# A change to a kernel

A Trainium2 kernel in Tile. Each change is traced through the code before it is run; then its result is given, and at the end why.

## The inputs

From the reference program:

~~~python
D_MODEL = 1024
BATCH = 1
SEQ = 1024
DEPTH = 2
N_EVEN = (DEPTH + 1) // 2
N_ODD = DEPTH // 2
ALPHA = (2 * DEPTH) ** 0.25
BETA = (8 * DEPTH) ** -0.25
LN_EPS = 1e-5
SC_WIDTH = D_MODEL
SC_KERNEL = 3
SSM_INNER = D_MODEL
SSM_HEADDIM = 64
SSM_HEADS = SSM_INNER // SSM_HEADDIM
SSM_GROUPS = 2
SSM_STATE = 128
SSM_CONV = 4
SSM_CHUNK = 128
SSM_XBC = SSM_INNER + 2 * SSM_GROUPS * SSM_STATE
MIX0_IN = 3 * SC_WIDTH + SSM_INNER + SSM_XBC + SSM_HEADS
MIX0_OUT = SC_WIDTH + SSM_INNER
FOX_HEADS = 16
FOX_HEADDIM = D_MODEL // FOX_HEADS
FOX_WIDTH = FOX_HEADS * FOX_HEADDIM
FOX_IN = 3 * FOX_WIDTH + FOX_HEADS
FOX_BLOCK = 128
D_FF = 2816
FFN_KERNEL = 3
kernel_name = 'hybrid_sconv_ssd_fox_deepnorm'
~~~

The reference program's inputs, by name, type and shape:

~~~text
x: float32 [1, 1024, 1024]
sc_ssm_w_in: float32 [1, 1024, 5648]
sc_conv_w: float32 [1, 3, 1024]
ssm_conv_w: float32 [1, 4, 1536]
ssm_conv_b: float32 [1, 1536]
ssm_dt_bias: float32 [1, 16]
ssm_a_log: float32 [1, 16]
ssm_d: float32 [1, 16]
ssm_norm_g: float32 [1, 1024]
sc_ssm_w_out: float32 [1, 2048, 1024]
fox_w_in: float32 [1, 1024, 3088]
fox_b_f: float32 [1, 16]
fox_w_out: float32 [1, 1024, 1024]
ffn_w_up: float32 [2, 1024, 5632]
ffn_conv_w: float32 [2, 3, 5632]
ffn_conv_b: float32 [2, 5632]
ffn_w_down: float32 [2, 2816, 1024]
ln_mix_g: float32 [2, 1024]
ln_mix_b: float32 [2, 1024]
ln_ffn_g: float32 [2, 1024]
ln_ffn_b: float32 [2, 1024]
~~~

## The kernel

This version passes the check below. Parts that the changes do not touch are left out, as marked.

~~~python
import math
from contextlib import ExitStack
from itertools import chain
import concourse.bass as bass
import concourse.tile as tile
from concourse import mybir
from concourse._compat import with_exitstack
from concourse.masks import make_identity
F32 = mybir.dt.float32
F32R = mybir.dt.float32r
BF16 = mybir.dt.bfloat16
AF = mybir.ActivationFunctionType
# ... lines 13 to 15 left out
P = 128
L = 1024
D = 1024
NT = L // P
KD = D // P
NH = 16
DFF = 2816
NFF = DFF // P
ALPHA = 4.0 ** 0.25
EPS = 1e-5
MASKED = 1e38
LAG, VLAG = 2, 4
# ... lines 28 to 33 stand in the diff
        pool = lambda name, **k: ctx.enter_context(tc.tile_pool(name=name, **k))
        self.const = pool("const", bufs=1)
        self.xp = pool("xT", bufs=1)
        self.wp = pool("w", bufs=1)
        self.ps = pool("ps", bufs=1, space=PSUM)
        self.mm_next, self.after = 0, []
        self.low_engine = self.nc.vector
        self.dr = pool("dr", bufs=1, space=DRAM)
        self.small = pool("small", bufs=4)
        self.consts()
    def mm_ps(self):
        n, self.mm_next = self.mm_next, (self.mm_next + 1) % 3
        return self.ps.tile([P, L], F32, tag=f"mm{n}", name="mm")
    def sm_ps(self):
        return self.ps.tile([P, 512], F32, tag="sm", name="sm", bufs=2)
    def consts(self):
        nc, c, io = self.nc, self.const, self.io
        self.ident = c.tile([P, P], F32, name="ident")
        make_identity(nc, self.ident)
# ... lines 53 to 60 left out
    def params(self):
        nc, c, io = self.nc, self.const, self.io
        def load(name, shape, src):
# ... lines 64 to 66 left out
        self.ffn_cw = load("ffn_cw", [P, 2, 44, 3], io["ffn_conv_w"])
        self.ffn_cb = load("ffn_cb", [P, 2, 44], io["ffn_conv_b"])
# ... lines 69 to 77 left out
    def split(self, high, low, src, engine=None):
        self.nc.scalar.copy(high, src)
        (engine or self.nc.vector).tensor_sub(low, src, high.bitcast(F32))
    def raw(self, src):
        t = self.wp.tile([P, D], F32, tag="wraw", name="wraw", bufs=2)
        self.nc.sync.dma_start(t, src)
        return t
    def weight(self, src, into=None):
        h, l = into or [self.wp.tile([P, D], F32R, tag=t, name=t, bufs=2) for t in ("wh", "wl")]
        self.split(h, l, self.raw(src), self.low_engine)
        return h, l
    def pair(self, pool, tag, bufs):
        return [pool.tile([P, D], F32R, tag=tag + x, name=tag + x, bufs=bufs) for x in "hl"]
    def new_xT(self):
        self.xh = self.xp.tile([P, KD, L], F32R, tag="xh", name="xh")
        self.xl = self.xp.tile([P, KD, L], F32R, tag="xl", name="xl")
        self.fresh = 2
    def project(self, *srcs):
        nc = self.nc
        ws = [src if isinstance(src, (tuple, list)) else self.weight(src) for src in srcs]
        ps = [self.mm_ps() for _ in srcs]
        steps = [(half, k, t, n) for k in range(KD) for t in range(len(srcs)) for n in range(3) for half in range(2)]
        if self.fresh > 0:
            self.fresh -= len(srcs)
            steps.sort(key=lambda s: s[0])
        for half, k, t, n in steps:
            if half:
                while self.after:
                    self.after.pop(0)()
            h, l = ws[t]
            w, x = ((h, self.xh), (h, self.xl), (l, self.xh))[n]
            hs = slice(half * 512, half * 512 + 512)
            nc.tensor.matmul(ps[t][:, hs], lhsT=w[:, k * P:(k + 1) * P], rhs=x[:, k, hs],
                             start=(k == 0 and n == 0), stop=(k == KD - 1 and n == 2))
        return ps if len(srcs) > 1 else ps[0]
    def conv(self, out, ps, w, bias=None):
        nc = self.nc
        K = w.shape[-1]
        if bias is None:
            nc.scalar.activation(out, ps, AF.Copy, scale=w[:, K - 1:K])
        else:
            nc.scalar.activation(out, ps, AF.Identity, scale=w[:, K - 1:K], bias=bias)
# ... lines 120 to 129 stand in the diff
            for js in (range(n - late), range(n - late, n)):
                for i in block:
                    for j in js:
                        (yh, yl), (wh, wl) = ys[j], ws[j]
                        for m, (y, w) in enumerate(((yh, wh), (yh, wl), (yl, wh))):
                            for hs in (slice(0, 512), slice(512, D)):
                                nc.tensor.matmul(ps[i][:, hs], lhsT=y[:, i * P:(i + 1) * P], rhs=w[:, hs],
                                                 start=(j == 0 and m == 0), stop=(j == n - 1 and m == 2))
            while len(after) > XLAG - 1:
                after.pop(0)()
            after += [then for then in [evac(i, ps[i]) for i in block] if then]
    def log1p_exp_neg_abs(self, x, tmp):
        nc, V = self.nc, self.nc.vector
# ... lines 143 to 150 left out
        for c in (15, 13, 11, 9, 7, 5, 3):
            V.scalar_tensor_tensor(out=p, in0=p, scalar=1.0 / c, in1=z, op0=ALU.add, op1=ALU.mult)
        V.scalar_tensor_tensor(out=p, in0=p, scalar=1.0, in1=d, op0=ALU.add, op1=ALU.mult)
        return p
    def inv_sqrt(self, out, var, n):
        v = self.small.tile([P, n], F32, tag="isq", name="isq")
        self.nc.vector.tensor_scalar_add(v, var, EPS)
        self.nc.gpsimd.tensor_tensor(out, v, self.nhalf[:, :n], op=ALU.pow)
    def thin_weight(self, src, into):
        nc = self.nc
        raw = self.wp.tile([P, KD, P], F32, tag="wraw", name="wraw", bufs=2)
        nc.gpsimd.memset(raw, 0.0)
        nc.sync.dma_start(raw[:, :, :NH], src)
        self.split(*into, raw.rearrange("p k c -> p (k c)"))
        return into
    def token_major_16(self, ps, t):
        nc = self.nc
        nc.scalar.copy(t[:NH], ps[:NH])
        tp = self.sm_ps()
        for i in range(NT):
            nc.tensor.transpose(tp[:, i * NH:(i + 1) * NH], t[:NH, i * P:(i + 1) * P], self.ident[:NH, :NH])
        return tp
    def ln_params(self, pool, g, b, tag=None):
        t = [pool.tile([P, D], F32, name=n, **(dict(tag=tag, bufs=2) if tag else {})) for n in ("lng", "lnb")]
        for x, src in zip(t, (g, b)):
            self.nc.sync.dma_start(x, src.broadcast_to([P, D]))
        return t
    def layer_norm(self, r, ps, rsum, lg, lb, spare=None):
        nc, V = self.nc, self.nc.vector
        t = lambda name: self.small.tile([P, 1], F32, tag=name, name=name)
        nm, sq, rs = t("nm"), t("sq"), t("rs")
        V.tensor_scalar_mul(nm, rsum, -1.0 / D)
        squares, y = (ps, r) if spare is None else (spare, ps)
        nc.scalar.activation(squares, r, AF.Square, bias=nm, accum_out=sq)
        V.scalar_tensor_tensor(out=y, in0=r, scalar=nm, in1=lg, op0=ALU.add, op1=ALU.mult)
        V.tensor_scalar(sq, sq, 1.0 / D, EPS, op0=ALU.mult, op1=ALU.add)
        nc.gpsimd.tensor_tensor(rs, sq, self.nhalf[:, :1], op=ALU.pow)
        V.scalar_tensor_tensor(out=r, in0=y, scalar=rs, in1=lb, op0=ALU.mult, op1=ALU.add)
    def to_xT(self, i, r):
        nc = self.nc
        ts = slice(i * P, (i + 1) * P)
        for q in range(2):
            ps = self.sm_ps()
            for k in range(4):
                nc.tensor.transpose(ps[:, k * P:(k + 1) * P], r[:, (4 * q + k) * P:(4 * q + k + 1) * P], self.ident)
            ks = slice(4 * q, 4 * q + 4)
            self.split(self.xh[:, ks, ts], self.xl[:, ks, ts], ps.rearrange("p (k t) -> p k t", k=4))
    def ffn(self, layer, r, last):
        nc, tc, io = self.nc, self.tc, self.io
        xh, xl = self.xh, self.xl
        with tc.tile_pool(name=f"ffn{layer}", bufs=1) as fp:
            lg, lb = self.ln_params(fp, io["ln_ffn_g"][layer], io["ln_ffn_b"][layer])
            rsum = self.small.tile([P, NT], F32, tag="rsum", name="rsum", bufs=1)
            def up(j):
# ... lines 205 to 207 left out
                for c in (j, NFF + j):
                    ps = begun.pop(0) if begun else self.project(io["ffn_w_up"][layer, c])
                    a = fp.tile([P, L], F32, tag="ug", name="ug", bufs=4)
                    self.conv(a, ps, self.ffn_cw[:, layer, c], self.ffn_cb[:, layer, c:c + 1])
                    t.append(a)
                u, g = t
                nc.scalar.activation(g, g, AF.Silu)
                nc.vector.tensor_mul(u, u, g)
                h, l = self.pair(fp, "y", 4)
                self.split(h, l, u)
                return h, l
            spare = fp.tile([P, D], BF16, name="spare")
            ys = []
            groups = [range(g, g + 2) for g in range(0, NFF - 4, 2)] + [range(NFF - 4, NFF)]
            for group in groups:
                first, final = group[0] == 0, group[-1] == NFF - 1
                while len(ys) < min(group[-1] + 2, NFF):
                    ys.append(up(len(ys)))
                ws = []
                for n, j in enumerate(group):
                    into = self.pair(fp, "w", 3) if n < 3 else \
                        [fp.tile([P, D], F32R, tag="ug", name="w" + x, bufs=4) for x in "hl"]
                    ws.append(self.weight(io["ffn_w_down"][layer, j], into))
                if final and not last:
                    self.new_xT()
                def evac(i, ps):
                    nc.vector.scalar_tensor_tensor(out=r[i], in0=r[i], scalar=ALPHA if first else 1.0, in1=ps,
                                                   op0=ALU.mult, op1=ALU.add,
                                                   **({"accum_out": rsum[:, i:i + 1]} if final else {}))
                    if final:
                        self.layer_norm(r[i], ps, rsum[:, i:i + 1], lg, lb, spare if i > 4 else None)
                        if last:
                            nc.sync.dma_start(io["out"][i * P:(i + 1) * P, :], r[i])
# ... lines 241 to 246 stand in the diff
        win = io["sc_ssm_w_in"]
        self.new_xT()
        self.fresh = 0
        first = []
        for k in range(KD):
            if k < 2:
                first.append(self.weight(win[32 + k]))
            raw = self.rp.tile([P, L], F32, tag=f"r{k}", name="xraw")
            nc.sync.dma_start(raw, io["xT"][k])
            self.split(self.xh[:, k, :], self.xl[:, k, :], raw)
# ... lines 257 to 275 stand in the diff
                V.tensor_scalar_max(dtr, dtr, 0.0)
                V.scalar_tensor_tensor(out=dt, in0=lp, scalar=2.0, in1=dtr, op0=ALU.mult, op1=ALU.add)
                ea = self.small.tile([P, NH], F32, tag="ea", name="ea", bufs=1)
                nc.scalar.activation(ea, self.a_log, AF.Exp)
                V.scalar_tensor_tensor(out=chead(dta), in0=chead(dt), scalar=-1.0, in1=over_c(ea),
                                       op0=ALU.mult, op1=ALU.mult)
                aps = self.sm_ps()
                nc.tensor.matmul(aps[:, :P], lhsT=self.tri, rhs=dta, start=True, stop=True)
                acs, eacs, cd, dtd = sm("acs"), sm("eacs"), sm("cd"), sm("dtd")
                V.tensor_copy(acs, aps[:, :P])
                nc.scalar.activation(eacs, aps[:, :P], AF.Exp)
                tps = self.sm_ps()
                nc.tensor.matmul(tps[:, :P], lhsT=self.ones, rhs=dta, start=True, stop=True)
                nc.scalar.activation(cd, tps[:, :P], AF.Exp)
                V.tensor_sub(dtd, tps[:, :P], acs)
                nc.scalar.activation(dtd, dtd, AF.Exp)
                V.tensor_mul(dtd, dtd, dt)
                rps = self.sm_ps()
                nc.tensor.transpose(rps[:, :P], acs, self.ident)
# ... lines 295 to 314 stand in the diff
                        for c in range(4):
                            nc.tensor.transpose(tp[:, c * P:(c + 1) * P], a[:, (4 * q + c) * P:(4 * q + c + 1) * P], self.ident)
                        if j >= 8:
                            nc.scalar.copy(b[:, q * 512:q * 512 + 512], tp)
# ... lines 319 to 324 stand in the diff
                    gs = slice(g * 512, g * 512 + 512)
                    hs = slice(c * NH + g * 8, c * NH + g * 8 + 8)
# ... lines 327 to 333 stand in the diff
                                        acs[:, hs.start + h:hs.start + h + 1], 0.0, op0=ALU.subtract, op1=ALU.min)
# ... lines 335 to 351 stand in the diff
                    V.tensor_mul(heads(xc), heads(xc), self.d_skip[:, g * 8:g * 8 + 8].unsqueeze(2).broadcast_to([P, 8, 64]))
                    V.tensor_add(xc, xc, yps)
# ... lines 354 to 364 stand in the diff
                            V.tensor_mul(heads(S), heads(state[g]), per_head(cd, 64))
                            V.tensor_add(S, S, sps)
# ... lines 367 to 377 stand in the diff
                    nc.sync.dma_start(ya_d[j], q)
                    for g in range(2):
                        ssd(j, g)
            rstd = self.const.tile([P, 16], F32, name="rstd")
            def inv_rms(g, total):
                qps = self.sm_ps()
                for i in range(NT):
                    nc.tensor.matmul(qps[:, i:i + 1], lhsT=total[:, i * P:(i + 1) * P], rhs=self.ones[:, 0:1],
                                     start=True, stop=True)
                ms = self.small.tile([P, NT], F32, tag="ms", name="ms", bufs=1)
                V.tensor_scalar_mul(ms, qps[:, :NT], 1.0 / 512)
                self.inv_sqrt(rstd[:, g * NT:(g + 1) * NT], ms, NT)
            for j in range(8):
# ... lines 391 to 397 stand in the diff
                    hs = slice(q * 512, q * 512 + 512)
                    for c in range(4):
# ... lines 400 to 406 stand in the diff
                else:
                    V.tensor_add(total, total, sq)
# ... lines 409 to 424 stand in the diff
                        gcol = self.norm_g[:, j - 8:j - 7]
                        nc.scalar.activation(h, raw, AF.Copy, scale=gcol)
# ... lines 427 to 457 stand in the diff
            nc.sync.dma_start(x_d[i * P:(i + 1) * P, :], r_in[i])
        with tc.tile_pool(name="fox", bufs=1) as fp:
            scratch = [t[:, n * P:(n + 1) * P] for t in
                       [self.rp.tile([P, L], F32, tag=f"r{k}", name="scratch") for k in (6, 7)] for n in range(5)]
            tmp = scratch.pop
            mask = tmp()
            nc.gpsimd.memset(mask, 0.0)
# ... lines 465 to 469 left out
            V.tensor_copy(identr, self.ident)
            fps = self.token_major_16(self.project(self.thin_weight(io["fox_w_f"], [self.wp.tile([P, D], F32R, tag=t, name=t, bufs=2) for t in ("wh", "wl")])), self.rp.tile([P, L], F32, tag="r5", name="t16"))
            fl = tmp()
            chead = lambda a: a.rearrange("p (c h) -> p c h", h=NH)
            V.tensor_add(chead(fl), chead(fps[:, :P]), self.b_f.unsqueeze(1).broadcast_to([P, NT, NH]))
            lp = self.log1p_exp_neg_abs(fl, [tmp() for _ in range(4)])
            V.tensor_scalar_min(fl, fl, 0.0)
            lf = tmp()
            V.scalar_tensor_tensor(out=lf, in0=lp, scalar=-2.0, in1=fl, op0=ALU.mult, op1=ALU.add)
            cps = self.sm_ps()
            before = tmp()
            V.memset(before[:, :NH], 0.0)
            for i in range(NT - 1):
# ... lines 483 to 493 left out
            half = [slice(0, 512), slice(512, L)]
            sides = [(slice(0, 64), slice(64, P)), (slice(64, P), slice(0, 64))]
            tiles, done, early = {}, set(), []
            first, second, wide = [self.mm_ps() for _ in range(3)]
            places = [t[:, h] for h in half for t in (first, second)]
            def evacuations(pr, kind, n, ps):
# ... lines 500 to 508 left out
                if kind == "v":
# ... lines 510 to 516 left out
                    cs = slice(4 * n, 4 * n + 4)
# ... lines 518 to 534 left out
            def projections():
                work = [(pr, kind, base + pr) for pr in range(8) for kind, base in (("q", 0), ("k", 8), ("v", 16))]
                ready, pending = self.weight(win[work[0][2]]), iter(())
                for u, (pr, kind, _) in enumerate(work):
                    w, ready = ready, None
                    for n in range(2):
                        place = places.pop(0)
                        for m in range(KD * 3):
# ... lines 543 to 549 left out
                            if m == 0 and n == 0 and u + 1 < len(work):
                                ready = self.weight(win[work[u + 1][2]])
# ... lines 552 to 565 left out
            def scores(pr, e, i):
                q, kh, kl = [tiles[pr, kind][e] for kind in ("q", "kh", "kl")]
                n = (i + 1) * P
                ts = slice(i * P, n)
                if i == 0:
                    cb = bias[pr, e] = rotating("cb", [(self.rp, "r7"), (fp, "cb1")])
                    nc.sync.dma_start(cb, cum_d[2 * pr + e].rearrange("c t -> (c t)").unsqueeze(0).broadcast_to([P, L]))
                cb = bias[pr, e]
                parts = [slice(b, min(b + 512, n)) for b in range(0, n, 512)]
# ... lines 575 to 583 left out
                sm = self.small.tile([P, 1], F32, tag="sum", name="sum", bufs=8)
# ... lines 585 to 588 left out
            def weigh(pr, e, i):
# ... lines 590 to 595 left out
                for b in range(0, i + 1, 4):
# ... lines 597 to 601 left out
                    cs = slice(i % 2 * P, i % 2 * P + P)
                    self.split(pt[b // 2][:, :m, cs], pt[b // 2 + 1][:, :m, cs], tv)
                    yield 0.5 if i > 3 else 1.0
            def values(pr, e, g):
# ... lines 606 to 610 left out
                ops = self.sm_ps()
                for j in range(2 * g + 2):
                    cs = slice(P if j == 2 * g + 1 else 0, 256)
# ... lines 614 to 626 left out
            def output_projection():
                yh, yl = [self.xp.tile([P, KD, L], F32R, tag=t, name="y" + t) for t in ("xh", "xl")]
                ws = [early[0]]
# ... lines 630 to 635 left out
                for i in range(NT):
                    x = self.raw(x_d[i * P:(i + 1) * P, :])
                    for h in half:
                        place = places.pop(0)
# ... lines 640 to 649 left out
                    if i in rests:
                        j = rests[i]
                        y, w = lefts[j] = places_of(j)
                        for into, src in ((y, o_d[j]), (w, io["fox_w_out"][j])):
                            raw = self.rp.tile([P, L], F32, tag="r7", name="late")
# ... lines 655 to 658 left out
            def places_of(j):
                own = lambda tag, bufs: fp.tile([P, L], F32R, tag=tag, name="late", bufs=bufs)
                weights = lambda: [self.wp.tile([P, D], F32R, tag=t, name="late", bufs=2) for t in ("wh", "wl")]
# ... lines 662 to 672 left out
            steps = chain(projections(), output_projection())
# ... lines 674 to 679 left out
            for n in range(len(items) + VLAG):
                tasks, share = [], 0
                if n < len(items):
# ... lines 683 to 687 left out
                    tasks.append(scores(pr, e, i))
                if 0 <= n - LAG < len(items):
                    tasks.append(weigh(*items[n - LAG]))
                if n >= VLAG and items[n - VLAG][2] % 2:
                    pr, e, i = items[n - VLAG]
                    fill({(pr, "v", h) for h in range(1 + i // 4)})
                    tasks.append(values(pr, e, i // 2))
# ... lines 695 to 698 left out
            for _ in steps:
                pass
            self.weight(io["fox_w_out"][7], lefts[7][1])
            ys, ws = zip(*(lefts[j] for j in range(4, 8)))
            r = [self.rp.tile([P, D], F32, tag=f"r{i}", name=f"r{i}") for i in range(NT)]
            for i in range(NT):
                nc.sync.dma_start(r[i], x_d[i * P:(i + 1) * P, :])
            lg, lb = [fp.tile([P, D], F32, tag=t, name=t) for t in ("s2", "cb1")]
            nc.sync.dma_start(lg, io["ln_mix_g"][1].broadcast_to([P, D]))
            nc.sync.dma_start(lb, io["ln_mix_b"][1].broadcast_to([P, D]))
            rsum = self.small.tile([P, NT], F32, tag="rsum", name="rsum", bufs=1)
            self.new_xT()
            def evac(i, ps):
                V.scalar_tensor_tensor(out=r[i], in0=r[i], scalar=1.0, in1=ps, op0=ALU.mult, op1=ALU.add,
                                       accum_out=rsum[:, i:i + 1])
                self.layer_norm(r[i], ps, rsum[:, i:i + 1], lg, lb)
                return lambda: self.to_xT(i, r[i])
            self.down(ys, ws, evac, late=1)
# ... lines 717 to 724 stand in the diff
def trunk(ctx, tc, io):
    Net(ctx, tc, io).run()
def _inputs(a):
    import numpy as np
    c = np.ascontiguousarray
    cols = lambda w: c(w.reshape(8, P, -1, P).transpose(2, 1, 0, 3).reshape(-1, P, D))
    rows = lambda w: c(w.reshape(-1, P, w.shape[-1]))
    by_ch = lambda w: c(w.reshape(-1, w.shape[-1] // P, P).transpose(2, 1, 0))
    thin = lambda w: c(w.reshape(8, P, NH).transpose(1, 0, 2))
    x = a["x"][0]
    w0, w1 = a["sc_ssm_w_in"][0], a["fox_w_in"][0]
    return {
        "x": c(x),
        "xT": c(x.T.reshape(8, P, L)),
        "sc_ssm_w_in": cols(w0[:, :5632]),
        "sc_ssm_w_dt": thin(w0[:, 5632:]),
# ... lines 741 to 747 left out
        "sc_ssm_w_out": rows(a["sc_ssm_w_out"][0]),
        "fox_w_in": cols(w1[:, :3072]),
        "fox_w_f": thin(w1[:, 3072:]),
        "fox_b_f": c(a["fox_b_f"]),
        "fox_w_out": rows(a["fox_w_out"][0]),
        "ffn_w_up": c(np.stack([cols(w) for w in a["ffn_w_up"]])),
# ... lines 754 to 761 left out
def build(arrays):
    import concourse.bacc as bacc
    nc = bacc.Bacc("TRN2", target_bir_lowering=False, num_devices=1)
    io = {n: nc.dram_tensor(f"in_{n}", a.shape, mybir.dt.from_np(a.dtype), kind="ExternalInput").ap()
          for n, a in arrays.items()}
    io["out"] = nc.dram_tensor("out", (L, D), F32, kind="ExternalOutput").ap()
# ... lines 768 to 777 left out
~~~

## The check

Each version is built for the chip and then run in the instruction-level simulator with its race detector on. The run must end, and the outputs must be finite and agree with the reference within bounds. A version can fail by a data race, a semaphore race, a deadlock, NaN or inf, wrong values, a read of memory that it has not written, or a refusal by the build. The simulator fills memory that was never written with NaN and refuses most reads of bytes that still belong to an earlier tile. Tile gives a tile its slot at its first write; tiles of one tag take their slots in the order in which the code first writes them, while other ready work may be reordered; a deadlock over slots is found when the kernel is built. The race detector takes semaphore waits and drains, with what follows from them, as order. Queue order serves between TensorE's matmuls and transposes, except in the row-tile case below; on another engine it does not order a compute instruction's write after an earlier compute instruction's read, whatever the distance. It also counts as data races, when nothing orders them, two engines on one PSUM bank and 32-partition quadrant, reads included; two matmuls from different row tiles of one tiling mode into one bank and quadrant; and two Pool instructions in which different Q7 cores both read or both write the same 16 partitions, the cores being counted from each operand's start partition. A wait on an engine's compute instruction covers its earlier compute instructions. Most reads of SBUF or PSUM bytes last written under another tensor's name are refused, padding included.

## Change 1, to the kernel above

~~~diff
--- before.py
+++ after.py
@@ -28,6 +28,12 @@
 XLAG = 2
 LEAD = 12
 FILL, FILL7 = 36, 72
+class Ring:
+    def __init__(self, places):
+        self.places, self.n = list(places), -1
+    def __call__(self):
+        self.n += 1
+        return self.places[self.n % len(self.places)]
 class Net:
     def __init__(self, ctx, tc, io):
         self.ctx, self.tc, self.nc, self.io = ctx, tc, tc.nc, io
@@ -120,10 +126,91 @@
         for s in range(1, K):
             nc.vector.scalar_tensor_tensor(out=out[:, s:], in0=ps[:, :L - s], scalar=w[:, K - 1 - s:K - s],
                                            in1=out[:, s:], op0=ALU.mult, op1=ALU.add)
-    def down(self, ys, ws, evac, late=0):
+    def big(self, pool, n, name, dtype=F32):
+        return pool.tile([P, 2, L], dtype, tag=f"{pool.name}{n}", name=name)
+    def two(self, *a):
+        t = self.big(*a)
+        return [t[:, 0, :], t[:, 1, :]]
+    def new_combinations(self):
+        flat = [self.xp.tile([P, KD, L], F32R, tag=t, name=t).rearrange("p k l -> p (k l)") for t in ("xh", "xl")]
+        at = [f[:, n * 2048:(n + 1) * 2048] for f in flat for n in range(4)]
+        at += [self.big(self.xe, n, "xc", F32R).rearrange("p k l -> p (k l)") for n in range(6)]
+        at = [a.rearrange("p (k l) -> p k l", k=4) for a in at]
+        self.xc = [(at[2 * m], at[2 * m + 1]) for m in range(7)]
+    def to_xc(self, m, i, half):
+        ps = self.sm_ps()
+        for k in range(4):
+            self.nc.tensor.transpose(ps[:, k * P:(k + 1) * P], half[:, k * P:(k + 1) * P], self.ident)
+        ts = slice(i % 4 * P, i % 4 * P + P)
+        h, l = self.xc[m]
+        self.split(h[:, :, ts], l[:, :, ts], ps.rearrange("p (k t) -> p k t", k=4))
+    def combine(self, i, r):
+        a, b = r[i], r[i + 4]
+        lo, hi = slice(0, 512), slice(512, D)
+        G = self.nc.gpsimd
+        self.to_xc(2, i, b[:, hi])
+        G.tensor_tensor(a[:, lo], b[:, lo], a[:, lo], op=ALU.subtract)
+        self.to_xc(3, i, a[:, lo])
+        G.tensor_tensor(b[:, lo], b[:, hi], b[:, lo], op=ALU.subtract)
+        self.to_xc(5, i, b[:, lo])
+        G.tensor_tensor(b[:, hi], b[:, hi], a[:, lo], op=ALU.subtract)
+        self.to_xc(4, i, b[:, hi])
+        G.tensor_tensor(a[:, hi], a[:, hi], b[:, hi], op=ALU.subtract)
+        self.to_xc(6, i, a[:, hi])
+    def pair_weights(self, a, b, ops, sums):
+        G = self.nc.gpsimd
+        lo, hi = slice(0, 512), slice(512, D)
+        ah, al = ops(), ops()
+        self.split(ah, al, a)
+        s12, s34 = sums(), sums()
+        G.tensor_tensor(s12[:, lo], b[:, lo], b[:, hi], op=ALU.add)
+        G.tensor_tensor(s34[:, lo], a[:, lo], b[:, lo], op=ALU.subtract)
+        G.tensor_tensor(s12[:, hi], s12[:, lo], a[:, lo], op=ALU.subtract)
+        G.tensor_tensor(s34[:, hi], a[:, hi], s12[:, hi], op=ALU.subtract)
+        bb = ops()
+        self.split(bb[:, lo], bb[:, hi], b[:, hi])
+        parts = []
+        for s in (s12, s34):
+            h, l = ops(), ops()
+            self.split(h, l, s)
+            parts += [(h[:, lo], l[:, lo]), (h[:, hi], l[:, hi])]
+        s1, s2, s3, s4 = parts
+        return dict(a11=(ah[:, lo], al[:, lo]), a12=(ah[:, hi], al[:, hi]), a22=(bb[:, lo], bb[:, hi]),
+                    s1=s1, s2=s2, s3=s3, s4=s4)
+    def multiply(self, bank, w, m, more=False):
+        x = self.xc[m]
+        steps = [(k, n) for k in range(4) for n in range(3)]
+        for k, n in steps:
+            a, b = ((0, 0), (0, 1), (1, 0))[n]
+            self.nc.tensor.matmul(bank, lhsT=w[a][:, k * P:(k + 1) * P], rhs=x[b][:, k, :],
+                                  start=not more and (k, n) == steps[0], stop=(k, n) == steps[-1],
+                                  skip_group_check=True)
+    def pair_begin(self, w, c):
+        xy = self.mm_ps()
+        x, y = xy[:, :512], xy[:, 512:]
+        self.multiply(x, w["a11"], 0)
+        self.multiply(y, w["a12"], 1)
+        self.nc.scalar.copy(c[:, 0, :], x)
+        self.nc.vector.tensor_add(c[:, 0, :], c[:, 0, :], y)
+        return x
+    def pair_end(self, w, c, x):
+        nc, V = self.nc, self.nc.vector
+        zv = self.mm_ps()
+        z, v = zv[:, :512], zv[:, 512:]
+        self.multiply(z, w["s1"], 3)
+        nc.scalar.copy(c[:, 3, :], z)
+        self.multiply(v, w["s3"], 5)
+        V.tensor_add(c[:, 3, :], c[:, 3, :], v)
+        self.multiply(x, w["s2"], 4, more=True)
+        nc.scalar.copy(c[:, 1:3, :], x.unsqueeze(1).broadcast_to([P, 2, 512]))
+        V.tensor_add(c[:, 3, :], c[:, 3, :], x)
+        self.multiply(z, w["s4"], 2, more=True)
+        self.multiply(v, w["a22"], 6, more=True)
+        V.tensor_add(c[:, 1:3, :], c[:, 1:3, :], zv.rearrange("p (a b) -> p a b", a=2))
+    def down(self, ys, ws, evac, late=0, order=range(NT)):
         nc = self.nc
         n = len(ys)
-        blocks = [range(3)] + [[i] for i in range(3, NT)] if late else [[i] for i in range(NT)]
+        blocks = [order[:3]] + [[i] for i in order[3:]] if late else [[i] for i in order]
         after = self.after
         for block in blocks:
             ps = {i: self.mm_ps() for i in block}
@@ -241,6 +328,90 @@
                         else:
                             return lambda: self.to_xT(i, r[i])
                 self.down([ys[j] for j in group], ws, evac, late=1 if final else 0)
+    def ffn_pairs(self, layer):
+        nc, tc, io = self.nc, self.tc, self.io
+        V = nc.vector
+        y_d = self.dr.tile([NFF, P, L], F32, name="y_d")
+        first = [self.rp.tile([P, L], F32, tag=f"r{i}", name="wr") for i in (0, 4)]
+        rt = lambda i: self.rp.tile([P, L], F32R, tag=f"r{i}", name="wo")
+        ops = Ring([rt(1), rt(5), rt(2), rt(6), *self.two(self.eb, 3, "wo", F32R), rt(3), rt(7)])
+        sums = Ring(self.two(self.eb, 2, "ws"))
+        cs = Ring([self.big(self.eb, n, "c").rearrange("p k l -> p (k l)").rearrange("p (a b) -> p a b", a=4)
+                   for n in range(2)])
+        wide = {t: [self.wp.tile([P, L], F32, tag=t, name=n, bufs=2) for n in ns]
+                for t, ns in (("wraw", ("wr", "wr")), ("wh", ("wr", "ug")), ("wl", ("ug", "ug")))}
+        raws = Ring(wide["wraw"] + wide["wh"][:1])
+        ug = Ring(wide["wh"][1:] + wide["wl"])
+        def prepare(j):
+            src = [io["ffn_w_up"][layer, c] for c in (j, NFF + j)]
+            t = first if j == 0 else [raws(), raws()]
+            for a, b in zip(t, src):
+                nc.sync.dma_start(a, b)
+            return self.pair_weights(*t, ops, sums)
+        def gate(j, c):
+            flat = c.rearrange("p a b -> p (a b)")
+            u, g = ug(), ug()
+            for a, n, s in ((u, j, slice(0, L)), (g, NFF + j, slice(L, 2 * L))):
+                self.conv(a, flat[:, s], self.ffn_cw[:, layer, n], self.ffn_cb[:, layer, n:n + 1])
+            nc.scalar.activation(g, g, AF.Silu)
+            V.tensor_mul(u, u, g)
+            nc.sync.dma_start(y_d[j], u)
+        ready = prepare(0)
+        ops.places += [rt(0), rt(4)]
+        w, c = ready, cs()
+        x = self.pair_begin(w, c)
+        while self.after:
+            self.after.pop(0)()
+        for j in range(NFF):
+            ready = prepare(j + 1) if j + 1 < NFF else None
+            self.pair_end(w, c, x)
+            if ready:
+                c2 = cs()
+                x = self.pair_begin(ready, c2)
+            gate(j, c)
+            if ready:
+                w, c = ready, c2
+        r = [self.rp.tile([P, D], F32, tag=f"r{i}", name=f"r{i}") for i in range(NT)]
+        for i in range(NT):
+            nc.sync.dma_start(r[i], self.x_d[i * P:(i + 1) * P, :])
+        lg, lb = [self.wp.tile([P, D], F32, tag="wl", name=n, bufs=2) for n in ("lng", "lnb")]
+        nc.sync.dma_start(lg, io["ln_ffn_g"][layer].broadcast_to([P, D]))
+        nc.sync.dma_start(lb, io["ln_ffn_b"][layer].broadcast_to([P, D]))
+        staged = Ring([self.wp.tile([P, D], F32, tag=t, name="raw", bufs=2) for t in ("wraw", "wraw", "wh", "wh")])
+        rsum = self.small.tile([P, NT], F32, tag="rsum", name="rsum", bufs=1)
+        spare = self.eb.tile([P, D], BF16, tag="spare", name="spare")
+        of = lambda pool, n: self.two(pool, n, "yw", F32R)
+        fours = lambda a: [a[n:n + 4] for n in range(0, len(a), 4)]
+        side = lambda: fours([t for n in range(6) for t in of(self.xe, n)] + of(self.eb, 0) + of(self.eb, 1))
+        corner = lambda: [of(self.eb, 2) + of(self.eb, 3)]
+        def centre():
+            t = [self.xp.tile([P, KD, L], F32R, tag=t, name="yw" + t) for t in ("xh", "xl")]
+            return fours([a[:, k, :] for a in t for k in range(KD)])
+        groups = [corner, side, lambda: centre() + corner(), side, centre, side]
+        done = 0
+        for n, places in enumerate(groups):
+            begins, final = n == 0, n == len(groups) - 1
+            ys, ws = [], []
+            for place in places():
+                for into, src in ((ys, y_d[done]), (ws, io["ffn_w_down"][layer, done])):
+                    raw = staged()
+                    nc.sync.dma_start(raw, src)
+                    h, l = place[2 * (into is ws):][:2]
+                    self.split(h, l, raw)
+                    into.append((h, l))
+                done += 1
+            if final:
+                self.new_xT()
+            def evac(i, ps):
+                V.scalar_tensor_tensor(out=r[i], in0=r[i], scalar=ALPHA if begins else 1.0, in1=ps,
+                                       op0=ALU.mult, op1=ALU.add,
+                                       **({"accum_out": rsum[:, i:i + 1]} if final else {}))
+                if final:
+                    self.layer_norm(r[i], ps, rsum[:, i:i + 1], lg, lb, spare if i > 4 else None)
+                    return lambda: self.to_xT(i, r[i])
+            self.down(ys, ws, evac, late=1 if final else 0)
+        assert done == NFF
+        return r
     def mixer0(self):
         nc, tc, io = self.nc, self.tc, self.io
         V = nc.vector
@@ -257,19 +428,31 @@
         ya_d = self.dr.tile([8, P, L], F32, name="ya_d")
         acs_d = self.dr.tile([P, P], F32, name="acs_d")
         u_d = self.dr.tile([8, P, L], F32, name="u_d")
-        with ExitStack() as s1:
-            cq = s1.enter_context(tc.tile_pool(name="cq", bufs=1))
+        self.x_d = self.dr.tile([L, D], F32, name="x_d")
+        halves = lambda t: [t[:, :512], t[:, 512:]]
+        cv = Ring(self.two(self.eb, 0, "cv"))
+        if True:
             xs = [self.rp.tile([P, D], F32, tag=f"r{c}", name=f"xs{c}") for c in range(NT)]
-            with ExitStack() as s2:
-                sp = s2.enter_context(tc.tile_pool(name="ssd", bufs=1))
-                thin = self.thin_weight(io["sc_ssm_w_dt"], [cq.tile([P, D], F32R, tag="q", name="w16", bufs=2) for _ in "hl"])
-                third = self.weight(win[34], [sp.tile([P, D], F32R, tag="R", name="w34", bufs=3) for _ in "hl"])
+            if True:
+                rest = self.two(self.xe, 1, "Rx")
+                rx, xdts = rest[:1], Ring(halves(rest[1]))
+                bcs = self.two(self.xe, 2, "bc") + self.two(self.xe, 3, "bc")
+                btoks = self.two(self.xe, 4, "btok")
+                rest = self.two(self.xe, 5, "xy")
+                xdds, yos = Ring(halves(rest[0])), Ring(halves(rest[1]))
+                rest = self.two(self.eb, 2, "S")
+                Ss = [Ring(halves(t)) for t in rest]
+                rest = self.two(self.eb, 3, "sm")
+                places = [t[:, n * P:(n + 1) * P] for t in rest for n in range(8)]
+                cbs = Ring([places.pop(), places.pop()])
+                thin = self.thin_weight(io["sc_ssm_w_dt"], self.two(self.eb, 1, "thin", F32R))
+                third = self.weight(win[34], self.two(self.xe, 0, "third", F32R))
                 started = self.project(*first)
                 self.params()
-                sm = lambda name: sp.tile([P, P], F32, name=name)
+                sm = lambda name: places.pop()
                 chead = lambda a: a.rearrange("p (c h) -> p c h", h=NH)
                 over_c = lambda a: a.unsqueeze(1).broadcast_to([P, NT, NH])
-                dps = self.token_major_16(self.project(thin), cq.tile([P, L], F32, tag="cv", name="t16", bufs=2))
+                dps = self.token_major_16(self.project(thin), cv())
                 dtr, dt, dta = sm("dtr"), sm("dt"), sm("dta")
                 V.tensor_add(chead(dtr), chead(dps[:, :P]), over_c(self.dt_bias))
                 lp = self.log1p_exp_neg_abs(dtr, [sm(n) for n in ("e", "d", "z", "p")])
@@ -295,20 +478,21 @@
                 acsT = sm("acsT")
                 V.tensor_copy(acsT, rps[:, :P])
                 nc.sync.dma_start(acs_d, acsT)
+                qq = Ring(self.two(self.eb, 1, "q"))
                 bch, cch, btok = [], [], []
                 for j in range(12):
                     ps = started[j] if j < 2 else self.project(third if j == 2 else win[32 + j])
                     if j < 8:
-                        a = cq.tile([P, L], F32, tag="cv", name="cv", bufs=2)
+                        a = cv()
                     else:
-                        a = sp.tile([P, L], F32, name=f"bc{j}")
+                        a = bcs[j - 8]
                         (bch if j < 10 else cch).append(a)
                     self.conv(a, ps, self.ssm_cw[:, j], self.ssm_cb[:, j:j + 1])
                     nc.scalar.activation(a, a, AF.Silu)
                     if j >= 10:
                         continue
                     if j >= 8:
-                        b = sp.tile([P, L], F32, name=f"btok{j - 8}")
+                        b = btoks[j - 8]
                         btok.append(b)
                     for q in range(2):
                         tp = self.sm_ps()
@@ -319,6 +503,7 @@
                         else:
                             for c in range(4):
                                 nc.scalar.copy(xs[4 * q + c][:, j * P:(j + 1) * P], tp[:, c * P:(c + 1) * P])
+                Rs = Ring(self.two(self.xe, 0, "R") + rx)
                 state = [None, None]
                 def ssd(c, g):
                     cs = slice(c * P, (c + 1) * P)
@@ -327,7 +512,7 @@
                     heads = lambda a: a.rearrange("p (h d) -> p h d", h=8)
                     per_head = lambda a, n: a[:, hs].unsqueeze(2).broadcast_to([P, 8, n])
                     xc = xs[c][:, gs]
-                    R = sp.tile([P, L], F32, tag="R", name="R", bufs=3)
+                    R = Rs()
                     nc.sync.dma_start(R, acs_d[hs, :].rearrange("h t -> (h t)").unsqueeze(0).broadcast_to([P, L]))
                     for h in range(8):
                         V.tensor_scalar(R[:, h * P:(h + 1) * P], R[:, h * P:(h + 1) * P],
@@ -335,17 +520,17 @@
                     nc.scalar.activation(R, R, AF.Exp)
                     cps = self.sm_ps()
                     nc.tensor.matmul(cps[:, :P], lhsT=bch[g][:, cs], rhs=cch[g][:, cs], start=True, stop=True)
-                    cb = sp.tile([P, P], F32, tag="cb", name="cb", bufs=2)
+                    cb = cbs()
                     V.tensor_mul(cb, cps[:, :P], self.tri)
                     V.tensor_mul(heads(R), heads(R), cb.unsqueeze(1).broadcast_to([P, 8, P]))
-                    xdt = sp.tile([P, 512], F32, tag="xdt", name="xdt", bufs=2)
+                    xdt = xdts()
                     V.tensor_mul(heads(xdt), heads(xc), per_head(dt, 64))
                     yps = self.sm_ps()
                     for h in range(8):
                         nc.tensor.matmul(yps[:, h * 64:(h + 1) * 64], lhsT=R[:, h * P:(h + 1) * P],
                                          rhs=xdt[:, h * 64:(h + 1) * 64], start=True, stop=True)
                     if c < NT - 1:
-                        xdd = sp.tile([P, 512], F32, tag="xdd", name="xdd", bufs=2)
+                        xdd = xdds()
                         V.tensor_mul(heads(xdd), heads(xc), per_head(dtd, 64))
                         sps = self.sm_ps()
                         nc.tensor.matmul(sps, lhsT=btok[g][:, cs], rhs=xdd, start=True, stop=True)
@@ -354,11 +539,11 @@
                     if c > 0:
                         ops = self.sm_ps()
                         nc.tensor.matmul(ops, lhsT=cch[g][:, cs], rhs=state[g], start=True, stop=True)
-                        yo = sp.tile([P, 512], F32, tag="yo", name="yo", bufs=2)
+                        yo = yos()
                         V.tensor_mul(heads(yo), heads(ops), per_head(eacs, 64))
                         V.tensor_add(xc, xc, yo)
                     if c < NT - 1:
-                        S = sp.tile([P, 512], F32, tag=f"S{g}", name=f"S{g}", bufs=2)
+                        S = Ss[g]()
                         if c == 0:
                             V.tensor_copy(S, sps)
                         else:
@@ -367,11 +552,11 @@
                         state[g] = S
                 for j in range(8):
                     ps = self.project(win[8 + j])
-                    cc = cq.tile([P, L], F32, tag="cv", name="cv", bufs=2)
+                    cc = cv()
                     nc.scalar.copy(cc, ps)
                     ps = self.project(win[16 + j])
                     V.tensor_mul(cc, cc, ps)
-                    q = cq.tile([P, L], F32, tag="q", name="q", bufs=2)
+                    q = qq()
                     self.conv(q, cc, self.sc_cw[:, j])
                     ps = self.project(win[j])
                     V.tensor_mul(q, q, ps)
@@ -391,7 +576,7 @@
                 ps = self.project(win[24 + j])
                 if j == 4:
                     inv_rms(0, total)
-                u = cq.tile([P, L], F32, tag="cv", name="u", bufs=2)
+                u = cv()
                 nc.scalar.activation(u, ps, AF.Silu)
                 for q in range(2):
                     tp = self.sm_ps()
@@ -400,7 +585,7 @@
                         nc.tensor.transpose(tp[:, c * P:(c + 1) * P], xs[4 * q + c][:, j * P:(j + 1) * P], self.ident)
                     V.tensor_mul(u[:, hs], u[:, hs], tp)
                 nc.sync.dma_start(u_d[j], u)
-                sq = cq.tile([P, L], F32, tag="q", name="sq", bufs=2)
+                sq = qq()
                 nc.scalar.activation(sq, u, AF.Square)
                 if j % 4 == 0:
                     total = sq
@@ -409,16 +594,15 @@
             r = [self.rp.tile([P, D], F32, tag=f"r{i}", name=f"r{i}") for i in range(NT)]
             for i in range(NT):
                 nc.sync.dma_start(r[i], io["x"][i * P:(i + 1) * P, :])
-            op = s1.enter_context(tc.tile_pool(name="op", bufs=1))
-            lg, lb = self.ln_params(cq, io["ln_mix_g"][0], io["ln_mix_b"][0], "q")
+            of = lambda pool, n: self.two(pool, n, "yw", F32R)
+            weights = lambda: [self.wp.tile([P, D], F32R, tag=t, name="yw", bufs=2) for t in ("wh", "wl")]
             rsum = self.small.tile([P, NT], F32, tag="rsum", name="rsum", bufs=1)
-            spare = [self.xp.tile([P, KD, L], F32R, tag=t, name="y" + t) for t in ("xh", "xl")]
-            for g in range(4):
-                final = g == 3
+            x_d, spare = self.x_d, []
+            def operands(chunks, places, stage=self.raw):
                 ys, ws = [], []
-                for j in range(4 * g, 4 * g + 4):
-                    h, l = self.pair(op, "y", 4) if g % 3 == 0 else [t[:, j - 4, :] for t in spare]
-                    raw = self.raw(ya_d[j] if j < 8 else u_d[j - 8])
+                for j, (y, w) in zip(chunks, places, strict=True):
+                    h, l = y
+                    raw = stage(ya_d[j] if j < 8 else u_d[j - 8])
                     if j < 8:
                         self.split(h, l, raw)
                     else:
@@ -427,31 +611,62 @@
                         V.scalar_tensor_tensor(out=l, in0=raw, scalar=gcol, in1=h.bitcast(F32),
                                                op0=ALU.mult, op1=ALU.subtract)
                     ys.append((h, l))
-                    ws.append(self.weight(io["sc_ssm_w_out"][j], self.pair(op, "w", 4) if j % 6 < 4 else None))
-                if final:
-                    self.new_xT()
-                def evac(i, ps):
-                    if g == 0:
-                        V.scalar_tensor_tensor(out=r[i], in0=r[i], scalar=ALPHA, in1=ps, op0=ALU.mult, op1=ALU.add)
-                    elif g == 1:
-                        V.tensor_add(r[i], r[i], ps)
-                    else:
-                        k = (g - 2) * NT + i
-                        V.scalar_tensor_tensor(out=r[i], in0=ps, scalar=rstd[:, k:k + 1], in1=r[i],
-                                               op0=ALU.mult, op1=ALU.add,
-                                               **({"accum_out": rsum[:, i:i + 1]} if final else {}))
-                    if final:
-                        self.layer_norm(r[i], ps, rsum[:, i:i + 1], lg, lb)
-                        return lambda: self.to_xT(i, r[i])
-                self.down(ys, ws, evac)
+                    h, l = w
+                    self.split(h, l, stage(io["sc_ssm_w_out"][j]))
+                    ws.append((h, l))
+                return ys, ws
+            def evac(i, ps):
                 if g == 0:
-                    inv_rms(1, total)
+                    V.scalar_tensor_tensor(out=r[i], in0=r[i], scalar=ALPHA, in1=ps, op0=ALU.mult, op1=ALU.add)
+                elif g < 3:
+                    k = (g - 1) * NT + i
+                    V.scalar_tensor_tensor(out=r[i], in0=ps, scalar=rstd[:, k:k + 1], in1=r[i],
+                                           op0=ALU.mult, op1=ALU.add)
+                else:
+                    V.scalar_tensor_tensor(out=r[i], in0=r[i], scalar=1.0, in1=ps, op0=ALU.mult, op1=ALU.add,
+                                           accum_out=rsum[:, i:i + 1])
+                    self.layer_norm(r[i], ps, rsum[:, i:i + 1], lg, lb)
+                    nc.sync.dma_start(x_d[i * P:(i + 1) * P, :], r[i])
+                    def then():
+                        if i < 4:
+                            self.to_xc(0, i, r[i][:, :512])
+                            self.to_xc(1, i, r[i][:, 512:])
+                        else:
+                            self.combine(i - 4, r)
+                    return then
+            g = 0
+            X, E = [lambda n, pool=pool: of(pool, n) for pool in (self.xe, self.eb)]
+            places = [(X(0), X(1)), (X(2), X(3)), (X(4), X(5)), (E(2), E(3)), (weights(), weights())]
+            self.down(*operands(range(5), places), evac)
+            inv_rms(1, total)
+            g = 1
+            centre = [self.xp.tile([P, KD, L], F32R, tag=t, name="yw" + t) for t in ("xh", "xl")]
+            places = [([t[:, k, :] for t in centre], [t[:, k + 4, :] for t in centre]) for k in range(4)]
+            self.down(*operands(range(8, 12), places), evac)
+            g = 2
+            places = [(X(0), X(1)), (X(2), X(3)), (X(4), X(5)), (E(2), E(3))]
+            self.down(*operands(range(12, 16), places), evac)
+            g = 3
+            lg, lb = self.two(self.eb, 1, "ln")
+            nc.sync.dma_start(lg, io["ln_mix_g"][0].broadcast_to([P, D]))
+            nc.sync.dma_start(lb, io["ln_mix_b"][0].broadcast_to([P, D]))
+            centre = [self.xp.tile([P, KD, L], F32, tag=t, name="raw" + t) for t in ("xh", "xl")]
+            staged = Ring([t[:, k, :] for k in range(3) for t in centre])
+            def stage(src):
+                t = staged()
+                nc.sync.dma_start(t, src)
+                return t
+            raws = [self.wp.tile([P, D], F32R, tag="wraw", name="yw", bufs=2) for _ in range(2)]
+            places = [(E(0), weights()), (weights(), raws), (E(2), E(3))]
+            final = operands(range(5, 8), places, stage)
+            self.new_combinations()
+            self.down(*final, evac, late=1, order=[0, 4, 1, 5, 2, 6, 3, 7])
         return r
     def attention(self, r_in):
         nc, tc, io = self.nc, self.tc, self.io
         V = nc.vector
         win = io["fox_w_in"]
-        x_d = self.x_d = self.dr.tile([L, D], F32, name="x_d")
+        x_d = self.x_d
         o_d = self.o_d = self.dr.tile([8, P, L], F32, name="o_d")
         cum_d = self.dr.tile([NH, NT, P], F32, name="cum_d")
         for i in range(NT):
@@ -717,8 +932,9 @@
         return r
     def run(self):
         self.rp = self.ctx.enter_context(self.tc.tile_pool(name="r", bufs=1))
-        r = self.mixer0()
-        self.ffn(0, r, False)
+        with self.tc.tile_pool(name="xe", bufs=1) as self.xe, self.tc.tile_pool(name="eb", bufs=1) as self.eb:
+            self.mixer0()
+            r = self.ffn_pairs(0)
         r = self.attention(r)
         self.ffn(1, r, True)
 @with_exitstack
~~~

### Trace

1. The hunks, in order.
   - `Ring`: a counter over a fixed list of views.
   - New helpers: `big`/`two` (8 KiB tags xe0-5, eb0-3), `new_combinations` (seven operand pairs over xh, xl and xe), `to_xc`, `combine`, `pair_weights`, `multiply`, `pair_begin`, `pair_end`. `down` takes an `order`.
   - `ffn_pairs`: r0-r7, eb, wp and xe are reused; y_d is new DRAM.
   - `mixer0`: the pools cq, ssd and op become ring views; x_d moves earlier. The output projection is four calls with evac `g`, and the last one uses order [0, 4, 1, 5, 2, 6, 3, 7].
   - `run`: opens xe and eb, and calls `ffn_pairs(0)`.

2. Is there space? xe is 6 x 8 = 48 KiB. eb is 4 x 8 + 2 (spare) = 34 KiB. The sum is 82 KiB. The old `ffn` pool holds ug 16, y 32, w 24, ln 8, spare 2 = 82 KiB, and `ffn(1)` still opens it. The peak of these pools does not grow.

3. Do the small places in `mixer0` suffice? eb3 gives 16 blocks of [128,128]. Two go to `cbs`; dtr, dt, dta, e, d, z, p, acs, eacs, cd, dtd and acsT are 12. Fourteen of 16 are used, so no pop fails.

4. Is an old tile still used after its tag is rewritten? `thin` (eb1) is read by the projection for `dps`, before `qq` is built on eb1. `third` (xe0) is last read at j == 2, before `Rs`. Both are closed by program order.

5. Is the `qq` ring equal to the old tag "q" with two buffers? The short-conv loop calls `q = qq()` eight times, so n ends at 7. In the gate loop, j = 0 gives n = 8, place 0, and `total = sq`. j = 1 gives place 1, and the add is right. j = 2 gives n = 10, place 0, which is `total` itself. `nc.scalar.activation(sq, u, AF.Square)` overwrites the sum, and `V.tensor_add(total, total, sq)` doubles it. j = 3 adds place 1. The result is 2·sq2 + sq3 in place of sq0 + sq1 + sq2 + sq3. The same happens for j = 4..7, starting at n = 12. The old code asked the pool for a free slot, and a live `total` kept its own. `rstd` is therefore finite and far off for both groups: a wrong-value fault on every schedule, visible only at the final comparison.

6. PSUM in `pair_begin`/`pair_end`: x and y are columns 0-511 and 512-1023 of an mm tile, one 2 KiB bank each. The first group on x starts with `start=True`; the later `multiply(x, w["s2"], 4, more=True)` has no start. By the Trainium skill's PSUM page, a matmul without `first_mm` adds where the bit is set, and engine reads change no bits. The mm tags go xy0 = n, zv0 = n+1, xy1 = n+2, zv1 = n, so a live x is not given away. Partial sums survive.

7. GpSimd operands: `combine` and `pair_weights` use only SBUF halves in float32. None is PSUM, so the rule that GpSimd cannot touch PSUM is kept.

8. Which deferred functions remain when the last `down` ends? With late=1 the blocks are [0,4,1], [5], [2], [6], [3], [7]. `while len(after) > XLAG - 1` with XLAG = 2 leaves one entry before each addition.
   - After block 1: [0, 4, 1].
   - Block [5]: pops 0 and 4, leaving [1, 5].
   - Block [2]: [5, 2].
   - Block [6]: [2, 6].
   - Block [3]: [6, 3].
   - Block [7]: pops 6, leaving [3, 7].

   So `then` of 3 (`to_xc(0, 3, ...)`, `to_xc(1, 3, ...)`) and of 7 (`combine(3, r)`) have not been traced when `mixer0` returns.

9. Can `prepare(0)` write places those functions still read? `first` is r0 and r4, both finished. The seven `ops()` calls give r1, r5, r2, r6, two halves of eb3, then r3. Old r3 is still to be read by the pending functions. The r3 write is the low part of s34, and it waits for the old tile's release. The first `pair_begin` needs a11 and a12 in r1 and r5, not s34, and the pending functions do not need s34 either. No cycle is shown: other ready work may pass the waiting split.

10. Does `pair_begin` read what the pending functions write? The order in `ffn_pairs` is:
    `x = self.pair_begin(w, c)`
    `while self.after:`
    `    self.after.pop(0)()`
    `pair_begin` calls `self.multiply(x, w["a11"], 0)` and `self.multiply(y, w["a12"], 1)`. Each uses `rhs=x[b][:, k, :]`, all 512 columns. `to_xc(m, i, half)` writes only `ts = slice(i % 4 * P, i % 4 * P + P)`. For m = 0 and 1, columns 0-127, 128-255 and 256-383 come from i = 0, 1, 2. Columns 384-511 come only from i = 3, which is pending.

11. Does another line write those columns first, or drain the list? `pair_weights`, `multiply` and `prepare` pop nothing. `project`, which empties `after` before its second half, is not called between. Tile follows traced order between conflicting accesses, so the matmuls precede the splits of i = 3, and the later writes only wait for these reads.

12. What do those bytes hold? `xc[0]` is the first two 8 KiB pieces of the new xh tile, and `xc[1]` the next two. Earlier that slot held the staging tile "rawxh" and, before it, the g = 1 operands "ywxh". The new xh got its slot at the first `to_xc`, but columns 384-511 of each k row were never written under its name. The very first `multiply`, k = 0, n = 0, reads them. The skill pages give no initial value for this; the stated check refuses such a read.

13. Weighing. The ring overwrite of step 5 is certain but surfaces only when outputs are compared. The read of step 10 is equally certain on every schedule and comes during the run, at the first matmul of `ffn_pairs`. The r3 slot wait of step 9 is the remaining chance of an earlier stop at build, and no cycle was found there. The forecast is a refused read of bytes that still belong to an earlier tile.

Verdict before the run: it reads memory that it has not written, or goes out of bounds (chance of passing: 3 in 100).

### Result

The version read memory that it had not written, or went out of bounds.

~~~text
RuntimeError: Attempt to read data for sbuf tensor xh_4514 (id: 256) accessed memory that's potentially conflicting with
  - rawxh_4485 (line 653, id: 245)
~~~

## Trying a fix

Step 10 names the fault: `xh_4514`'s last 128 columns come from the pending i = 3 function, so the slot still holds `rawxh_4485`. The flush must precede the reader. Two other live places are spared likewise: step 5's `total`, and `w`'s, overwritten when `prepare(j + 1)` precedes `pair_end`.

~~~diff
--- before.py
+++ after.py
@@ -357,13 +357,13 @@
             V.tensor_mul(u, u, g)
             nc.sync.dma_start(y_d[j], u)
+        while self.after:
+            self.after.pop(0)()
         ready = prepare(0)
         ops.places += [rt(0), rt(4)]
         w, c = ready, cs()
         x = self.pair_begin(w, c)
-        while self.after:
-            self.after.pop(0)()
         for j in range(NFF):
+            self.pair_end(w, c, x)
             ready = prepare(j + 1) if j + 1 < NFF else None
-            self.pair_end(w, c, x)
             if ready:
                 c2 = cs()
@@ -586,4 +586,6 @@
                     V.tensor_mul(u[:, hs], u[:, hs], tp)
                 nc.sync.dma_start(u_d[j], u)
+                if j % 4 > 1:
+                    qq.n += 1
                 sq = qq()
                 nc.scalar.activation(sq, u, AF.Square)
~~~

Flushing before `prepare(0)` writes every column first and also puts the old r3 and r7 reads ahead of their reuse. Seven new places beside five live ones exceeded ten; after `pair_end` none is live. Skipping a place at j % 4 of 2 and 3 keeps `total`. No tile or byte is added. The main risk is a further fault in the long new path, such as the accuracy of the combined products. Chance of passing: 80 in 100.

The patched version passed the check.

The run confirms the three edits (the earlier flush, `pair_end` before `prepare(j + 1)`, and the skipped place) together, not each alone; the patched version was not run on a chip. The flush cures the reported read. "`xh_4514`'s last 128 columns" is loose: they are columns 384-511 of each 512-column row of `xc[0]` and `xc[1]`. By the code, popping just i = 3 before `pair_begin` would also write every column that `pair_begin` reads; that was not run. What is given up is tracing `prepare` ahead of the flush and of `pair_end`; a longer `ops` ring could keep the latter.

## Why change 1 failed

The deciding rule is the check's: for most reads, these matmuls' among them, bytes must be written under the tile's name before they are read. Before the change, blocks 0 to 7 in order left 6 and 7 pending, and `project` with `fresh` set read the first half, columns of i = 0 to 3, before draining. A chip would be harmed too (not run): Tile keeps traced order between conflicting accesses, so these matmuls would multiply stale data.

The trace in hindsight. Steps 8, 10 and 11 decided it, and they hold. Step 9's doubt about the r3 slot is settled as far as the build goes: it finished, and a read was refused during the run. Step 5's second fault stands in the code though no run shows it alone; in the patched version `qq.n += 1` keeps j = 2 and 3 off `total`'s place. No step counted the `ops` ring: `prepare(1)` takes places 7, 8, 9, 0, 1, 2, 3, and places 2 and 3 hold the `bb` and first `s12` part that `pair_end` of j = 0 still reads. The patched version traces `pair_end` first.

To carry over. Where a change reorders work whose tail is deferred in a list, count which entries are still pending at the first reader placed before the drain, and check that none of them writes columns this reader takes. Where a ring of fixed places stands in for a pool, count the places still live when it wraps.
